# A change to a kernel

A Trainium2 kernel in Tile for eight cores. Each change is traced through the code before it is run; then its result is given, and at the end why.

## The inputs

From the reference program:

~~~python
D_MODEL = 1024
BATCH = 1
SEQ = 1024
DEPTH = 1
ATTN_W = D_MODEL // 2
N_ATTN_HEADS = 8
HEAD_DIM = ATTN_W // N_ATTN_HEADS
POOL_W = D_MODEL - ATTN_W
POOL_WINDOWS = (2, 4, 8, 16)
POOL_C = POOL_W // len(POOL_WINDOWS)
IN_COLS = 3 * ATTN_W + N_ATTN_HEADS + POOL_W
D_FF = 2816
CONV_W = 3
Q_BLOCK = 128
EPS = 1e-6
kernel_name = "hybrid_fox_pool_convffn_adaln"
_drawn_inputs = setup_float32
def setup_float32(seed: int = 0) -> dict:
    key = jax.random.key(0)
    ks = jax.random.split(key, 18)
    f32 = jnp.float32
    nrm = lambda k, shape, s: jax.random.normal(k, shape, f32) * s
    return {
        "x": nrm(ks[0], (BATCH, SEQ, D_MODEL), 1.0),
        "c": nrm(ks[1], (BATCH, D_MODEL), 1.0),
        "mod_w": nrm(ks[2], (DEPTH, D_MODEL, 6 * D_MODEL), 0.5 * D_MODEL ** -0.5),
        "mod_b": nrm(ks[3], (DEPTH, 6 * D_MODEL), 0.02),
        "norm1_g": 1.0 + nrm(ks[4], (DEPTH, D_MODEL), 0.02),
        "norm2_g": 1.0 + nrm(ks[5], (DEPTH, D_MODEL), 0.02),
        "w_in": nrm(ks[6], (DEPTH, D_MODEL, IN_COLS), D_MODEL ** -0.5),
        "b_f": jax.random.uniform(ks[7], (DEPTH, N_ATTN_HEADS), f32, 1.0, 6.0),
        "pool_w": nrm(ks[8], (DEPTH, len(POOL_WINDOWS), POOL_C, POOL_C), POOL_C ** -0.5),
        "pool_scale": 1.0 + nrm(ks[9], (DEPTH, POOL_W), 0.1),
        "w_out": nrm(ks[10], (DEPTH, ATTN_W + POOL_W, D_MODEL), (ATTN_W + POOL_W) ** -0.5),
        "ffn_up": nrm(ks[11], (DEPTH, D_MODEL, 2 * D_FF), D_MODEL ** -0.5),
        "ffn_conv_w": nrm(ks[12], (DEPTH, CONV_W, 2 * D_FF), CONV_W ** -0.5),
        "ffn_conv_b": nrm(ks[13], (DEPTH, 2 * D_FF), 0.02),
        "ffn_down": nrm(ks[14], (DEPTH, D_FF, D_MODEL), D_FF ** -0.5),
        "final_g": 1.0 + nrm(ks[15], (D_MODEL,), 0.02),
    }
def setup_float32(seed=0):
    import zlib
    import numpy as np
    out = dict(_drawn_inputs(seed))
    spreads = {}
    factors = {'norm1_g': 8.0, 'norm2_g': 8.0, 'pool_scale': 3.004, 'ffn_conv_b': 8.0, 'final_g': 2.855}
    for name, (base, spread) in spreads.items():
        noise = np.random.default_rng([zlib.crc32(name.encode()), seed]).standard_normal(out[name].shape)
        drawn = base * np.exp(spread * noise) if base else spread * noise
        out[name] = __import__('jax').numpy.asarray(drawn.astype(out[name].dtype))
    for name, factor in factors.items():
        out[name] = (out[name] * factor).astype(out[name].dtype)
    return out
def setup_inputs():
    return {k: jnp.asarray(v).astype(jnp.bfloat16) for k, v in setup_float32(0).items()}
~~~

## The kernel

This version passes the check below.

~~~python
import numpy as np
import ml_dtypes
from concourse import mybir
import concourse.bass as bass
from concourse.replica_groups import get_cc_xor_peer_info
BF = mybir.dt.bfloat16
F32 = mybir.dt.float32
A = mybir.AluOpType
AF = mybir.ActivationFunctionType
AX = mybir.AxisListType
G8 = [list(range(8))]
ALL = ("core_a", "core_b", "hbm")
NEG = -1.0e30
EPS = 1e-6
FT = ((0, 128), (128, 128), (256, 96))
def input_shard_spec():
    return {
        "w_out": (None, None, "core_a"),
        "ffn_down": (None, None, "core_a"),
        "final_g": ("core_a",),
    }
def _tables():
    k = np.arange(128)
    eye = np.eye(128, dtype=np.float32)
    sb = np.zeros((128, 384), np.float32)
    sb[:, 0:128] = eye
    sb[:, 128:256] = np.where(k[None, :] > k[:, None], NEG, 0.0)
    sb[:, 256:384] = np.where(k[:, None] > k[None, :], NEG, 0.0)
    sf = np.zeros((128, 384), np.float32)
    sf[:, 0:128] = eye
    sf[:, 128:256] = (k[:, None] <= k[None, :])
    sf[:, 256:384] = 1.0
    pb = np.zeros((8, 128, 272), np.float32)
    pf = np.zeros((8, 128, 10), np.float32)
    for r in range(8):
        w = (2, 4, 8, 16)[r // 2]
        d = k[None, :] - k[:, None]
        inside = (d >= 0) & (d < w)
        pb[r, :, 0:128] = inside / float(w) - eye
        pb[r, :, 128:256] = inside / np.minimum(k + 1, w)[None, :] - eye
        d2 = (k[None, :16] + 128) - k[:, None]
        pb[r, :, 256:272] = (d2 < w) / float(w)
        pf[r, :, 0] = 1.0 - r // 4
        pf[r, :, 1] = r // 4
        pf[r, :, 2 + r % 4] = 1.0
        pf[r, :, 6 + r % 4] = 1.0
    return sb.astype(ml_dtypes.bfloat16), sf, pb.astype(ml_dtypes.bfloat16), pf
def kernel(tc, ins, outs):
    nc = tc.nc
    ET = mybir.EngineType
    with tc.manual_schedule(engines={ET.PE, ET.Activation, ET.DVE, ET.SP, ET.Pool}):
        _body(tc, ins, outs)
def _body(tc, ins, outs):
    nc = tc.nc
    out = outs[0][0]
    n_sb, n_sf, n_pb, n_pf = _tables()
    t_sb = nc.inline_tensor(n_sb)
    t_sf = nc.inline_tensor(n_sf)
    t_pb = nc.inline_tensor(n_pb)
    t_pf = nc.inline_tensor(n_pf)
    SYNC = mybir.DependencyInfo(mybir.DependencyClass.Sync, mybir.DependencyReason.DATA)
    def after(later, earlier):
        tc.add_manual_dep(later.ins, earlier.ins.name, SYNC, reason="load order")
    x = ins["x"][0]
    mod_w = ins["mod_w"][0].rearrange("(k p) f -> p k f", p=128)
    w_in = ins["w_in"][0].rearrange("(k p) f -> p k f", p=128)
    w_out = ins["w_out"][0]
    up = ins["ffn_up"][0].rearrange("(k p) f -> p k f", p=128)
    dma = nc.sync.dma_start
    V, S, P, TE = nc.vector, nc.scalar, nc.gpsimd, nc.tensor
    from contextlib import ExitStack
    with ExitStack() as st:
        sb = st.enter_context(tc.sbuf_pool(name="sb", bufs=1))
        wk = st.enter_context(tc.sbuf_pool(name="wk", bufs=2))
        ps = st.enter_context(tc.psum_pool(name="ps", bufs=1))
        def mm_bank(shape=(128, 512), dtype=F32):
            return ps.tile(list(shape), dtype, name="mm", tag="mm", bufs=8)
        def T(name, shape, dtype=BF, tag=None):
            return sb.tile(list(shape), dtype, name=name, tag=tag or name)
        xn = T("xn", [128, 8, 1024], tag="b16a")
        xv = x.rearrange("(t p) f -> p t f", p=128)
        vec = T("vec", [29, 128])
        mbv = T("mbv", [2, 128])
        cst = T("cst", [128, 384])
        S.dma_start(out=vec[0:8, :], in_=ins["c"][:, :].rearrange("a (k p) -> (a k) p", p=128))
        S.dma_start(out=xn[:, 0, :], in_=xv[:, 0, :])
        S.dma_start(out=vec[8:16, :], in_=ins["norm1_g"][0:1, :].rearrange("a (k p) -> (a k) p", p=128))
        S.preload_act_table_set("natural_log_exp_and_others")
        dma(out=cst[:], in_=t_sb[:, :])
        pid = nc.sync.partition_id()
        mw1 = T("mw1", [128, 8, 256], tag="s4")
        for a in range(2):
            dma(out=mw1[:, 4 * a:4 * a + 4, :], in_=mod_w[:, 4 * a:4 * a + 4, bass.ds(pid * 256, 256)])
        mb = ins["mod_b"][0:1, :]
        dma(out=mbv[:], in_=mb[:, bass.ds(pid * 256, 256)].rearrange("a (k p) -> (a k) p", p=128))
        wvf = T("wvf", [128, 8, 65])
        wvs = T("wvs", [128, 8, 65])
        wus = T("wus", [128, 8, 64])
        wqk = T("wqk", [128, 8, 128])
        bf_b = T("bf_b", [128, 1])
        pwt = T("pwt", [128, 64])
        wug = T("wug", [128, 8, 128], tag="s2a")
        cfs = T("cfs", [128, 384], F32)
        dma(out=xn[:, 1, :], in_=xv[:, 1, :])
        dma(out=wvf[:, :, 0:64], in_=w_in[:, :, bass.ds(pid * 64 + 1024, 64)])
        dma(out=wvf[:, :, 64:65], in_=w_in[:, :, bass.ds(pid + 1536, 1)])
        dma(out=xn[:, 2, :], in_=xv[:, 2, :])
        gate0 = dma(out=xn[:, 3, :], in_=xv[:, 3, :])
        dma(out=bf_b[:], in_=ins["b_f"][0:1, bass.ds(pid, 1)].to_broadcast([128, 1]))
        dma(out=wqk[:, :, 0:64], in_=w_in[:, :, bass.ds(pid * 64, 64)])
        dma(out=wqk[:, :, 64:128], in_=w_in[:, :, bass.ds(pid * 64 + 512, 64)])
        dma(out=cfs[:], in_=t_sf[:, :])
        dma(out=wug[:], in_=w_in[:, :, bass.ds((pid // 2) * 128 + 1544, 128)])
        for t in range(4, 6):
            dma(out=xn[:, t, :], in_=xv[:, t, :])
        dma(out=pwt[:], in_=ins["pool_w"][0][bass.ds(pid // 2, 1), :, bass.ds((pid % 2) * 64, 64)].rearrange("a c d -> (a c) d"))
        for t in range(6, 8):
            dma(out=xn[:, t, :], in_=xv[:, t, :])
        dma(out=vec[24:28, :], in_=mb[:, bass.ds(pid * 512 + 2048, 512)].rearrange("a (k p) -> (a k) p", p=128))
        dma(out=vec[16:24, :], in_=ins["norm2_g"][0:1, :].rearrange("a (k p) -> (a k) p", p=128))
        for a in range(2):
            dma(out=vec[28:29, 64 * a:64 * a + 64], in_=ins["pool_scale"][0:1, bass.ds(pid * 64, 64)])
        cpb = T("cpb", [128, 272])
        dma(out=cpb[:], in_=t_pb[bass.ds(pid, 1), :, :].rearrange("a p f -> (a p) f"))
        cpf = T("cpf", [128, 10], F32)
        dma(out=cpf[:], in_=t_pf[bass.ds(pid, 1), :, :].rearrange("a p f -> (a p) f"))
        mw2 = T("mw2", [128, 8, 512], tag="b8")
        for a in range(2):
            dma(out=mw2[:, 4 * a:4 * a + 4, :], in_=mod_w[:, 4 * a:4 * a + 4, bass.ds(pid * 512 + 2048, 512)])
        wc = T("wc", [128, 8, 512])
        for a in range(2):
            dma(out=wc[64 * a:64 * a + 64, :, :], in_=w_out[512 * a:512 * a + 512, :].rearrange("(r p) f -> p r f", p=64))
        xo = T("xo", [128, 2, 512])
        rbp = pid % 4
        chp = pid // 4
        for h in range(2):
            dma(out=xo[:, h, :], in_=x[bass.ds(rbp * 128 + h * 512, 128), bass.ds(chp * 512, 512)])
        cwn = T("cwn", [8, 352])
        for gv in range(2):
            dma(out=cwn[3 * gv:3 * gv + 3, :], in_=ins["ffn_conv_w"][0][:, bass.ds(pid * 352 + gv * 2816, 352)])
            dma(out=cwn[6 + gv:7 + gv, :], in_=ins["ffn_conv_b"][0:1, bass.ds(pid * 352 + gv * 2816, 352)])
        wup = T("wup", [128, 8, 704])
        for a in range(4):
            for gv in range(2):
                gate2 = dma(out=wup[:, 2 * a:2 * a + 2, gv * 352:(gv + 1) * 352],
                    in_=up[:, 2 * a:2 * a + 2, bass.ds(pid * 352 + gv * 2816, 352)])
                if a == 1 and gv == 0:
                    wup_gate = gate2
        fgb = T("fgb", [128, 512])
        gate1 = dma(out=fgb[:], in_=ins["final_g"][:].unsqueeze(0).to_broadcast([128, 512]))
        wd = T("wd", [128, 3, 8, 512])
        dv = ins["ffn_down"][0].rearrange("(r c) f -> c r f", c=352)
        for i, (o, m) in enumerate(FT):
            for a in range(4):
                dma(out=wd[0:m, i, 2 * a:2 * a + 2, :], in_=dv[o:o + m, 2 * a:2 * a + 2, :])
        ident, maskS, maskT = cst[:, 0:128], cst[:, 128:256], cst[:, 256:384]
        identf, tri, onesf = cfs[:, 0:128], cfs[:, 128:256], cfs[:, 256:384]
        bandm, band0, bandh = cpb[:, 0:128], cpb[:, 128:256], cpb[:, 256:272]
        sel0, sel1, pmask = cpf[:, 0:1], cpf[:, 1:2], cpf[:, 2:10]
        mixg = [T(f"mixg{h}", [128, 8, 128]) for h in range(2)]
        m2g = T("m2g", [128, 8, 4], F32)
        x1g = [[T(f"x1g{h}{e}", [128, 8, 256]) for e in range(2)] for h in range(2)]
        sqg = [T(f"sqg{h}", [128, 8], F32) for h in range(2)]
        fg = [[T(f"fg{h}{i}", [128, 8, 128]) for i in range(3)] for h in range(2)]
        m1g = T("m1g", [128, 8, 2], F32)
        ygt = T("yg", [128, 2, 8, 258], F32, tag="yg")
        yg = [ygt[:, h] for h in range(2)]
        dsts = [ygt, m1g, m2g, *mixg, *x1g[0], *x1g[1], *sqg, *fg[0], *fg[1]]
        block = tc.collective(replica_groups=G8, shared_outs=[d[:] for d in dsts], sems=16)
        zz = T("zz", [128, 512])
        V.memset(zz[:], 0.0)
        cc = block.__enter__()
        s_m1, s_m2, s_mix0, s_mix1, s_x0, s_x1, s_q0, s_q1, s_y0, s_y1, *s_f = cc.sems
        late = {}
        ones_b = T("ones_b", [128, 1])
        V.memset(ones_b[:], 1.0)
        nhalf = T("nhalf", [128, 4], F32)
        P.memset(nhalf[:], -0.5)
        epst = T("epst", [128, 1], F32)
        P.memset(epst[:], EPS)
        qa = T("qa", [67, 1024])
        ka = T("ka", [67, 1024])
        va = T("va", [128, 8, 130])
        ONE2 = 1.0 + 16256.0 / 8388608.0
        def fills():
            P.memset(qa[64:67, :].bitcast(F32), ONE2)
            P.memset(va[:, :, 64:65], 1.0)
            P.memset(yg[0], 0.0)
            P.memset(yg[1], 0.0)
        def gather(dst, src, sem, pattern="R p f -> S p R f"):
            inc = cc.remote_dma_broadcast_einops(dst, src, remote_sem=sem, repeat=pattern)
            cc.wait_inc(sem, inc, acquire=[dst])
        def a2a(dst, src, sem):
            inc = cc.remote_dma_broadcast_einops(dst, src, remote_sem=sem, rearrange="R p S f -> S p R f")
            cc.wait_inc(sem, inc, acquire=[dst])
        def mean_eps(dst, ssq):
            V.tensor_scalar(out=dst, in0=ssq, scalar1=1.0 / 1024.0, scalar2=EPS, op0=A.mult, op1=A.add)
        def warm(n):
            for _ in range(n):
                wp = mm_bank()
                TE.matmul(wp[:], zz[:, 0:128], zz[:], start=True, stop=True)
        warm(5)
        ctp = mm_bank([128, 8], BF)
        TE.transpose(ctp[:], vec[0:8, :], ident[0:8, 0:8])
        cs = T("cs", [128, 8], F32)
        V.tensor_copy(out=cs[:], in_=ctp[:])
        ce = T("ce", [128, 8], F32)
        S.activation(out=ce[:], in_=cs[:], func=AF.Exp, scale=-1.0)
        V.tensor_scalar(out=ce[:], in0=ce[:], scalar1=1.0, scalar2=None, op0=A.add)
        V.reciprocal(out=ce[:], in_=ce[:])
        V.tensor_tensor(out=cs[:], in0=cs[:], in1=ce[:], op=A.mult)
        cact = T("cact", [128, 8, 2])
        V.tensor_copy(out=cact[:, :, 0], in_=cs[:])
        V.tensor_tensor(out=cact[:, :, 1], in0=cs[:], in1=cact[:, :, 0], op=A.subtract)
        def matvec(name, w, n, bias):
            p = mm_bank([128, n, 2])
            for i in range(n):
                for k in range(8):
                    TE.matmul(p[:, i, :], w[:, k, i * 128:(i + 1) * 128], cact[:, k, :], start=(k == 0), stop=(k == 7))
            m = T(name, [128, n], F32)
            first = V.tensor_tensor(out=m[:], in0=p[:, :, 0], in1=bias, op=A.add)
            if name == "m1":
                after(gate0, first)
            return m, V.tensor_tensor(out=m[:], in0=m[:], in1=p[:, :, 1], op=A.add)
        def keep(p, n):
            for _ in range(n):
                TE.matmul(p, zz[:, 0:128], zz[:, 0:p.shape[-1]], start=True, stop=True)
        vecT = T("vecT", [128, 29], F32)
        xT = T("xT", [128, 8, 1024], tag="b16b")
        ssx = T("ssx", [128, 8], F32)
        rsx = T("rsx", [128, 8], F32)
        rhl = T("rhl", [128, 8, 2])
        rsb = T("rsb", [128, 1024], F32)
        def x_tmm(t):
            tp = mm_bank([128, 1024], BF)
            for k in range(8):
                TE.transpose(tp[:, k * 128:(k + 1) * 128], xn[:, t, k * 128:(k + 1) * 128], ident)
            return tp
        def x_tev(t, tp):
            dst = xT[:, :, t * 128:(t + 1) * 128]
            src = tp[:].rearrange("p (k f) -> p k f", k=8)
            if t % 2:
                V.tensor_copy(out=dst, in_=src)
            else:
                S.copy(out=dst, in_=src)
        def x_transpose(t):
            x_tev(t, x_tmm(t))
        def x_gram(t):
            x_gram_b(t, x_gram_a(t))
        def x_gram_a(t):
            gp = mm_bank([128, 128])
            for k in range(8):
                v = xT[:, k, t * 128:(t + 1) * 128]
                TE.matmul(gp[:], v, v, start=(k == 0), stop=(k == 7))
            return gp
        def x_gram_b(t, gp):
            junk = wk.tile([128, 128], BF, name="junk", bufs=2)
            V.scalar_tensor_tensor(out=junk[:], in0=gp[:], scalar=1.0, in1=ident, op0=A.mult, op1=A.mult, accum_out=ssx[:, t:t + 1])
        def x_rstd(h):
            b = slice(4 * h, 4 * h + 4)
            mean_eps(rsx[:, b], ssx[:, b])
            S.activation(out=rsx[:, b], in_=rsx[:, b], func=AF.Ln)
            S.activation(out=rsx[:, b], in_=rsx[:, b], func=AF.Exp, scale=-0.5)
        def x_rstd_b(h):
            b = slice(4 * h, 4 * h + 4)
            V.tensor_copy(out=rhl[:, b, 0], in_=rsx[:, b])
            V.tensor_tensor(out=rhl[:, b, 1], in0=rsx[:, b], in1=rhl[:, b, 0], op=A.subtract)
        def x_rbc(h):
            rp = mm_bank()
            for j in range(4):
                for c in range(2):
                    TE.matmul(rp[:, j * 128:(j + 1) * 128], rhl[:, 4 * h + j, c:c + 1].to_broadcast([128, 128]), ident, start=(c == 0), stop=(c == 1))
            return rp
        def x_rbc_ev(h, rp):
            S.copy(out=rsb[:, h * 512:(h + 1) * 512], in_=rp[:])
        wuT = T("wuT", [128, 8, 128], tag="s2b")
        def pool_weights():
            tp = mm_bank([128, 1024], BF)
            for k in range(8):
                TE.transpose(tp[:, k * 128:(k + 1) * 128], wug[:, k, :], ident)
            return tp
        def pool_weights_a(tp):
            S.copy(out=wuT[:].rearrange("p k f -> p (k f)"), in_=tp[:])
        bu1 = T("bu1", [128, 2])
        bu = T("bu", [128, 64], F32)
        def pool_weights_b():
            bp = mm_bank([128, 1])
            for k in range(8):
                TE.matmul(bp[:], wuT_w(k), sh1[:, k:k + 1], start=(k == 0), stop=(k == 7))
            up_ = mm_bank([128, 8, 64])
            for k in range(8):
                TE.matmul(up_[:, k, :], wuT[:, k, :], pwt[:], start=True, stop=True)
            return bp, up_
        def pool_weights_ev(bp, up_):
            V.tensor_copy(out=bu1[:, 0:1], in_=bp[:])
            V.tensor_tensor(out=bu1[:, 1:2], in0=bp[:], in1=bu1[:, 0:1], op=A.subtract)
            V.tensor_tensor(out=wus[:], in0=up_[:], in1=a1[:].unsqueeze(2).to_broadcast([128, 8, 64]), op=A.mult)
        def pool_bias():
            bq = mm_bank([128, 64])
            for c in range(2):
                TE.matmul(bq[:], bu1[:, c:c + 1].to_broadcast([128, 128]), pwt[:], start=(c == 0), stop=(c == 1))
            V.tensor_copy(out=bu[:], in_=bq[:])
        def wuT_w(k):
            return wug[:, k, :]
        a1 = T("a1", [128, 8], F32)
        sh1 = T("sh1", [128, 8])
        bqk = T("bqk", [128, 1], F32)
        bq8 = T("bq8", [64, 1], F32)
        bvf = T("bvf", [128, 65], F32)
        def bias_qk():
            bqp = mm_bank([128, 1])
            for k in range(8):
                TE.matmul(bqp[:], wqk[:, k, :], sh1[:, k:k + 1], start=(k == 0), stop=(k == 7))
            V.tensor_copy(out=bqk[:], in_=bqp[:])
        def scale_qk():
            for k in range(8):
                if k in (1, 4):
                    S.mul(out=wqk[:, k, :], in_=wqk[:, k, :], mul=a1[:, k:k + 1])
                else:
                    (P if k % 2 else V).tensor_scalar(out=wqk[:, k, :], in0=wqk[:, k, :], scalar1=a1[:, k:k + 1], scalar2=None, op0=A.mult)
            V.tensor_scalar(out=bq8[:], in0=bqk[0:64, :], scalar1=0.125, scalar2=None, op0=A.mult)
        def scale_vf():
            V.tensor_tensor(out=wvs[:], in0=wvf[:], in1=a1[:].unsqueeze(2).to_broadcast([128, 8, 65]), op=A.mult)
        def bias_vf():
            bvp = mm_bank([128, 65])
            for k in range(8):
                TE.matmul(bvp[:], sh1[:, k:k + 1].to_broadcast([128, 128]), wvf[:, k, :], start=(k == 0), stop=(k == 7))
            V.tensor_copy(out=bvf[:], in_=bvp[:])
            V.tensor_tensor(out=bvf[:, 64:65], in0=bvf[:, 64:65], in1=bf_b[:], op=A.add)
        zf = T("zf", [128, 8], F32)
        lf = T("lf", [128, 9], F32)
        pre = T("pre", [128, 8], F32)
        P.memset(lf[:, 0:1], 0.0)
        fs = T("fs", [128, 8, 3])
        def qk_mm(h):
            tok = slice(h * 512, (h + 1) * 512)
            qp = mm_bank()
            for k in range(8):
                TE.matmul(qp[:], wqk[:, k, :], xT[:, k, tok], start=(k == 0), stop=(k == 7))
                if k == 3:
                    forget_b(h)
            forget_c(h)
            return qp
        def qk_evac(h, qp):
            tok = slice(h * 512, (h + 1) * 512)
            qt = wk.tile([128, 512], F32, name="qt", bufs=1)
            V.tensor_tensor(out=qt[:], in0=qp[:], in1=rsb[:, tok], op=A.mult)
            S.activation(out=qa[0:64, tok], in_=qt[0:64, :], func=AF.Identity, bias=bq8[:], scale=0.125)
            V.tensor_scalar(out=ka[0:64, tok], in0=qt[64:128, :], scalar1=bqk[64:128, :], scalar2=None, op0=A.add)
        def project(t, p, w):
            for k in range(8):
                TE.matmul(p[:, t % 4, :], xT[:, k, t * 128:(t + 1) * 128], w[:, k, :], start=(k == 0), stop=(k == 7))
        def scaled(h, p, name, n):
            z = wk.tile([128, 4, n], F32, name=name, tag="act", bufs=3)
            V.tensor_tensor(out=z[:], in0=p[:, :, 0:n], in1=rsx[:, 4 * h:4 * h + 4].unsqueeze(2).to_broadcast([128, 4, n]), op=A.mult)
            return z
        def zf_evac(h, p):
            b = slice(4 * h, 4 * h + 4)
            V.tensor_tensor(out=zf[:, b], in0=p[:, :, 64], in1=rsx[:, b], op=A.mult)
            V.tensor_tensor(out=zf[:, b], in0=zf[:, b], in1=bvf[:, 64:65].to_broadcast([128, 4]), op=A.add)
        def v_evac(h, p):
            b = slice(4 * h, 4 * h + 4)
            z = scaled(h, p, "zv", 64)
            P.tensor_tensor(out=va[:, b, 0:64], in0=z[:], in1=bvf[:, 0:64].unsqueeze(1).to_broadcast([128, 4, 64]), op=A.add)
        def u_mm(h, fill=0):
            p = mm_bank([128, 4, 64])
            keep(p[:].rearrange("p a b -> p (a b)"), fill)
            for t in range(4 * h, 4 * h + 4):
                project(t, p, wus)
            return p
        def u_evac(h, p):
            b = slice(4 * h, 4 * h + 4)
            z = scaled(h, p, "zu", 64)
            P.tensor_tensor(out=va[:, b, 65:129], in0=z[:], in1=bu[:].unsqueeze(1).to_broadcast([128, 4, 64]), op=A.add)
        def forget_a(h):
            b = slice(4 * h, 4 * h + 4)
            mn = wk.tile([128, 4], F32, name="mn")
            na = wk.tile([128, 4], F32, name="na")
            V.scalar_tensor_tensor(out=na[:], in0=zf[:, b], scalar=-1.0, in1=zf[:, b], op0=A.mult, op1=A.max)
            V.tensor_scalar(out=mn[:], in0=zf[:, b], scalar1=0.0, scalar2=None, op0=A.min)
            S.activation(out=na[:], in_=na[:], func=AF.Exp, scale=-1.0)
            S.activation(out=na[:], in_=na[:], func=AF.Ln, bias=1.0)
            return mn, na
        def forget_d(h, mn, na):
            V.tensor_tensor(out=lf[:, 4 * h + 1:4 * h + 5], in0=mn[:], in1=na[:], op=A.subtract)
            n = 4 * h + 4
            V.tensor_tensor_scan(out=pre[:, 0:n], data0=onesf[:, 0:n], data1=lf[:, 0:n], initial=0.0, op0=A.mult, op1=A.add)
        def forget_b(h):
            b = slice(4 * h, 4 * h + 4)
            fp = mm_bank([128, 4])
            TE.matmul(fp[:], tri, lf[:, 4 * h + 1:4 * h + 5], start=True, stop=False)
            TE.matmul(fp[:], onesf, pre[:, b], start=False, stop=True)
            nf = wk.tile([128, 4], F32, name="nf")
            V.tensor_scalar(out=fs[:, b, 0], in0=fp[:], scalar1=-1.0, scalar2=None, op0=A.mult)
            V.scalar_tensor_tensor(out=nf[:], in0=fp[:], scalar=-1.0, in1=fs[:, b, 0], op0=A.mult, op1=A.subtract)
            V.tensor_copy(out=fs[:, b, 1], in_=nf[:])
            V.tensor_tensor(out=fs[:, b, 2], in0=nf[:], in1=fs[:, b, 1], op=A.subtract)
        def forget_c(h):
            tp = mm_bank()
            for j in range(4):
                TE.matmul(tp[64:67, j * 128:(j + 1) * 128], fs[:, 4 * h + j, :], ident, start=True, stop=True)
            S.copy(out=ka[64:67, h * 512:(h + 1) * 512], in_=tp[64:67, :])
        mix = [T(f"mix{h}", [128, 2, 512]) for h in range(2)]
        mneg = T("mneg", [128, 8], F32)
        def pool_part(h):
            pp = mm_bank()
            for j in range(4):
                t = 4 * h + j
                TE.matmul(pp[64:128, j * 128:(j + 1) * 128], va[:, t, 65:129], band0 if t == 0 else bandm, start=True, stop=(t == 0))
                if t > 0:
                    TE.matmul(pp[64:128, j * 128:j * 128 + 16], va[:, t - 1, 65:129], bandh, start=False, stop=True)
            S.activation(out=mix[h][64:128, 0, :], in_=pp[64:128, :], func=AF.Identity, bias=0.0, scale=vecT[64:128, 28:29])
            P.tensor_copy(out=mix[h][64:128, 1, :], in_=mix[h][64:128, 0, :])
        sns = {}
        def s_rows(i, fill=0):
            n = (i + 1) * 128
            sns[i] = []
            mm = mneg[:, i:i + 1]
            if n > 512:
                part = wk.tile([128, 2], F32, name="part", bufs=4)
            for c, c0 in enumerate(range(0, n, 512)):
                c1 = min(n, c0 + 512)
                sn = mm_bank()
                if c == 0:
                    keep(sn[:], fill)
                TE.matmul(sn[:, 0:c1 - c0], qa[:, i * 128:(i + 1) * 128], ka[:, c0:c1], start=True, stop=c1 != n)
                if c1 == n:
                    TE.matmul(sn[:, i * 128 - c0:n - c0], ident, maskS, start=False, stop=True)
                V.tensor_reduce(out=mm if n <= 512 else part[:, c:c + 1], in_=sn[:, 0:c1 - c0], axis=AX.X, op=A.max, negate=True)
                sns[i].append((c0, c1, sn))
            if n > 512:
                V.tensor_tensor(out=mm, in0=part[:, 0:1], in1=part[:, 1:2], op=A.min)
        prs = {}
        at_done = []
        def s_exp(i):
            pr = prs[i] = wk.tile([128, 1024], BF, name="pr", tag="act", bufs=3)
            for c0, c1, sn in sns[i]:
                S.activation(out=pr[:, c0:c1], in_=sn[:, 0:c1 - c0], func=AF.Exp, bias=mneg[:, i:i + 1])
        def p_mm(i):
            tp = mm_bank([128, 8, 128], BF)
            for j in range(i + 1):
                TE.transpose(tp[:, j, :], prs[i][:, j * 128:(j + 1) * 128], ident)
            return tp
        def p_ev(i, tp, eng):
            h = i // 4
            if h not in late:
                late[h] = T(f"pT{h}", [128, 4, 4 * h + 4, 128], tag=("pT0", "b8")[h])
            pT = late[h][:, i % 4, 0:i + 1, :]
            prs[i] = pT
            if eng is V:
                V.tensor_copy(out=pT, in_=tp[:, 0:i + 1, :])
            else:
                S.copy(out=pT, in_=tp[:, 0:i + 1, :])
        def pv_mm(i, pv):
            for j in range(i + 1):
                TE.matmul(pv[:, i % 4, :], prs[i][:, j, :], va[:, j, 0:65], start=(j == 0), stop=(j == i))
        def pv_out(pv):
            rc = wk.tile([128, 4, 1], F32, name="rc")
            V.reciprocal(out=rc[:], in_=pv[:, :, 64:65])
            at = wk.tile([128, 4, 64], BF, name="at")
            at_done.append(V.tensor_tensor(out=at[:], in0=pv[:, :, 0:64], in1=rc[:].to_broadcast([128, 4, 64]), op=A.mult))
            return at
        def attn_mix(h, at):
            tps = [mm_bank([64, 512], BF) for _ in range(2)]
            for tp2 in tps:
                for qi in range(4):
                    TE.transpose(tp2[:, qi * 128:(qi + 1) * 128], at[:, qi, :], ident)
            S.copy(out=mix[h][0:64, 1, :], in_=tps[0][:])
            if h == 0:
                after(wup_gate, at_done[0])
            V.tensor_copy(out=mix[h][0:64, 0, :], in_=tps[1][:])
            a2a(mixg[h][:], mix[h][:].rearrange("p c (r f) -> p (c r) f", r=4), (s_mix0, s_mix1)[h])
        m2v = m2g[:].rearrange("p r i -> p (r i)")
        g1 = T("g1", [128, 4], F32)
        g2 = T("g2", [128, 4], F32)
        g2hl = T("g2hl", [128, 4, 2])
        a2o = T("a2o", [128, 4], F32)
        a2 = T("a2", [128, 8], F32)
        sh2 = T("sh2", [128, 8])
        def mod2():
            lo = wk.tile([128, 4], F32, name="lo")
            l2 = wk.tile([128, 4], F32, name="l2")
            V.tensor_scalar(out=lo[:], in0=m2v[:, 0:4], scalar1=sel0, scalar2=None, op0=A.mult)
            V.scalar_tensor_tensor(out=a2[:], in0=m2v[:, 16:24], scalar=1.0, in1=vecT[:, 16:24], op0=A.add, op1=A.mult)
            V.scalar_tensor_tensor(out=g1[:], in0=m2v[:, 4:8], scalar=sel1, in1=lo[:], op0=A.mult, op1=A.add)
            V.tensor_scalar(out=l2[:], in0=a2[:, 0:4], scalar1=sel0, scalar2=None, op0=A.mult)
            V.tensor_copy(out=sh2[:], in_=m2v[:, 8:16])
            V.scalar_tensor_tensor(out=a2o[:], in0=a2[:, 4:8], scalar=sel1, in1=l2[:], op0=A.mult, op1=A.add)
            l3 = wk.tile([128, 4], F32, name="l3")
            P.tensor_scalar(out=l3[:], in0=m2v[:, 24:28], scalar1=sel0, scalar2=None, op0=A.mult)
            P.tensor_scalar(out=g2[:], in0=m2v[:, 28:32], scalar1=sel1, scalar2=None, op0=A.mult)
            P.tensor_tensor(out=g2[:], in0=g2[:], in1=l3[:], op=A.add)
            P.tensor_copy(out=g2hl[:, :, 0], in_=g2[:])
            P.tensor_tensor(out=g2hl[:, :, 1], in0=g2[:], in1=g2hl[:, :, 0], op=A.subtract)
        def mod2_g2b():
            gp = mm_bank()
            g2b = late["g2b"] = T("g2b", [128, 512], F32, tag="s2a")
            for ct in range(4):
                for c in range(2):
                    TE.matmul(gp[:, ct * 128:(ct + 1) * 128], g2hl[:, ct, c:c + 1].to_broadcast([128, 128]), ident, start=(c == 0), stop=(c == 1))
            S.copy(out=g2b[:], in_=gp[:])
        def x_own():
            xoT = late["xoT"] = T("xoT", [128, 2, 4, 128], tag="s2b")
            for h in range(2):
                tp = mm_bank([128, 4, 128], BF)
                for ct in range(4):
                    TE.transpose(tp[:, ct, :], xo[:, h, ct * 128:(ct + 1) * 128], ident)
                S.copy(out=xoT[:, h, :, :], in_=tp[:])
        x1n = T("x1n", [128, 2, 512], F32, tag="s4")
        x1fs = [None, None]
        def mix_out(h):
            x1f = x1fs[h] = wk.tile([128, 4, 128], F32, name="x1f", bufs=2)
            x1b = wk.tile([128, 4, 128], BF, name="x1b", bufs=2)
            sq = wk.tile([128, 4, 128], BF, name="sq", bufs=2)
            sqs_[h] = sq
            sem = (s_x0, s_x1)[h]
            ops = []
            for ct in range(4):
                op = mm_bank([128, 128])
                for r in range(8):
                    TE.matmul(op[:], wc[:, r, ct * 128:(ct + 1) * 128], mixg[h][:, r, :], start=(r == 0), stop=(r == 7))
                ops.append(op)
            def evac(e):
                two = (2 * e, 2 * e + 1)
                for ct in two:
                    V.scalar_tensor_tensor(out=x1f[:, ct, :], in0=ops[ct][:], scalar=g1[:, ct:ct + 1], in1=late["xoT"][:, h, ct, :], op0=A.mult, op1=A.add)
                for ct in two:
                    V.tensor_scalar(out=x1b[:, ct, :], in0=x1f[:, ct, :], scalar1=a2o[:, ct:ct + 1], scalar2=None, op0=A.mult)
                S.activation(out=sq[:, two[0]:two[1] + 1, :], in_=x1f[:, two[0]:two[1] + 1, :], func=AF.Square)
                inc = cc.remote_dma_broadcast_einops(x1g[h][e][:], x1b[:, 2 * e:2 * e + 2, :].rearrange("p c f -> p (c f)"), remote_sem=sem, repeat="R p f -> S p R f")
                if e:
                    cc.wait_inc(sem, 2 * inc, acquire=[t[:] for t in x1g[h]])
            return evac
        sqs_ = [None, None]
        def mix_sq(h):
            sq = sqs_[h]
            sqp = mm_bank([128, 1])
            for ct in range(4):
                TE.matmul(sqp[:], sq[:, ct, :], ones_b[:], start=(ct == 0), stop=(ct == 3))
            sqs = wk.tile([128, 1], F32, name="sqs")
            V.tensor_copy(out=sqs[:], in_=sqp[:])
            gather(sqg[h][:].unsqueeze(2), sqs[:], (s_q0, s_q1)[h])
        def x1_nat(h):
            tp = mm_bank()
            for ct in range(4):
                TE.transpose(tp[:, ct * 128:(ct + 1) * 128], x1fs[h][:, ct, :], identf)
            S.copy(out=x1n[:, h, :], in_=tp[:])
        def ktile(h, k):
            return x1g[h][k % 4 // 2][:].rearrange("p (c r) (t f) -> p c t r f", c=2, t=2)[:, k // 4, k % 2]
        rbs = [None, None]
        def norm2_a(h):
            s4 = wk.tile([128, 4], F32, name="s4")
            V.tensor_tensor(out=s4[:], in0=sqg[h][:, 0:4], in1=sqg[h][:, 4:8], op=A.add)
            mean_eps(s4[:], s4[:])
            rb16 = rbs[h] = wk.tile([128, 4], BF, name="rb16")
            if h == 0:
                S.activation(out=s4[:], in_=s4[:], func=AF.Ln)
                S.activation(out=rb16[:], in_=s4[:], func=AF.Exp, scale=-0.5)
            else:
                P.tensor_tensor(out=rb16[:], in0=s4[:], in1=nhalf[:], op=A.pow)
        def norm2_b(h):
            rb16 = rbs[h]
            rp = mm_bank()
            for b in range(4):
                TE.matmul(rp[:, b * 128:(b + 1) * 128], rb16[:, b:b + 1].to_broadcast([128, 128]), ident, start=True, stop=True)
            rs = wk.tile([128, 512], BF, name="rs")
            S.copy(out=rs[:], in_=rp[:])
            for k in range(8):
                src = ktile(h, k)
                (P if k >= (4, 6)[h] else V).tensor_tensor(out=src, in0=src, in1=rs[:].rearrange("p (r f) -> p r f", r=4), op=A.mult)
        cwf = T("cwf", [128, 3, 8], F32)
        nb = T("nb", [128, 3, 2], F32)
        cbb = T("cbb", [128, 3, 2], F32)
        def ffn_consts(fill=0):
            cp = mm_bank([128, 3, 8], BF)
            bp = mm_bank([128, 3, 2])
            for i, (o, m) in enumerate(FT):
                TE.transpose(cp[0:m, i, :], cwn[:, o:o + m], ident[0:8, 0:8])
            for i, (o, m) in enumerate(FT):
                for gv in range(2):
                    for k in range(8):
                        TE.matmul(bp[0:m, i, gv:gv + 1], wup[:, k, gv * 352 + o:gv * 352 + o + m], sh2[:, k:k + 1], start=(k == 0), stop=(k == 7))
            return cp, bp
        bps = T("bps", [128, 3, 2], F32)
        def ffn_consts_b(cp, bp):
            at_ = late["a"] = T("a", [128, 3, 2, 1026], tag="b16b")
            for sl, m in ((slice(0, 2), 128), (slice(2, 3), 96)):
                V.tensor_copy(out=cwf[0:m, sl, :], in_=cp[0:m, sl, :])
            for sl, m in ((slice(0, 2), 128), (slice(2, 3), 96)):
                V.tensor_copy(out=bps[0:m, sl, :], in_=bp[0:m, sl, :])
            for sl, m in ((slice(0, 2), 128), (slice(2, 3), 96)):
                n = sl.stop - sl.start
                w = cwf[0:m, sl, :]
                P.tensor_scalar(out=nb[0:m, sl, :], in0=bps[0:m, sl, :], scalar1=-1.0, scalar2=None, op0=A.mult)
                P.tensor_tensor(out=cbb[0:m, sl, :], in0=w[:, :, 0:6:3], in1=w[:, :, 1:6:3], op=A.add)
                P.tensor_tensor(out=cbb[0:m, sl, :], in0=cbb[0:m, sl, :], in1=w[:, :, 2:6:3], op=A.add)
                P.tensor_tensor(out=cbb[0:m, sl, :], in0=cbb[0:m, sl, :], in1=bps[0:m, sl, :], op=A.mult)
                P.tensor_tensor(out=cbb[0:m, sl, :], in0=cbb[0:m, sl, :], in1=w[:, :, 6:8], op=A.add)
                P.tensor_copy(out=at_[0:m, sl, :, 0:2], in_=nb[0:m, sl, :].unsqueeze(3).to_broadcast([m, n, 2, 2]))
        cvs = {}
        def up_mm(h, i, gv, fill=0):
            o, m = FT[i]
            p = mm_bank()
            keep(p[:], fill)
            for k in range(8):
                TE.matmul(p[0:m, :], wup[:, k, gv * 352 + o:gv * 352 + o + m], ktile(h, k), start=(k == 0), stop=(k == 7))
            return p
        def up_part(h, gs, tiles, ks):
            for (i, gv), p in zip(gs, tiles):
                o, m = FT[i]
                for k in ks:
                    TE.matmul(p[0:m, :], wup[:, k, gv * 352 + o:gv * 352 + o + m], ktile(h, k), start=(k == 0), stop=(k == 7))
        def up_conv(h, i, gv, p):
            o, m = FT[i]
            a = late["a"][:, i, gv, :]
            s = 2 + h * 512
            S.copy(out=a[0:m, s:s + 512], in_=p[0:m, :])
            t0 = wk.tile([128, 512], BF, name="t0")
            S.activation(out=t0[0:m, :], in_=p[0:m, :], func=AF.Identity, bias=cbb[0:m, i, gv:gv + 1], scale=cwf[0:m, i, 3 * gv + 2:3 * gv + 3])
            t1 = wk.tile([128, 512], BF, name="t1")
            V.scalar_tensor_tensor(out=t1[0:m, :], in0=a[0:m, s - 1:s + 511], scalar=cwf[0:m, i, 3 * gv + 1:3 * gv + 2], in1=t0[0:m, :], op0=A.mult, op1=A.add)
            t2 = wk.tile([128, 512], BF, name=f"t2{gv}")
            V.scalar_tensor_tensor(out=t2[0:m, :], in0=a[0:m, s - 2:s + 510], scalar=cwf[0:m, i, 3 * gv:3 * gv + 1], in1=t1[0:m, :], op0=A.mult, op1=A.add)
            cvs[gv] = t2
        def up_act(h, i):
            o, m = FT[i]
            th = wk.tile([128, 512], BF, name="th")
            S.activation(out=th[0:m, :], in_=cvs[0][0:m, :], func=AF.Silu)
            at = wk.tile([128, 2, 512], BF, name="act", tag="act", bufs=3)
            V.tensor_tensor(out=at[0:m, 0, :], in0=th[0:m, :], in1=cvs[1][0:m, :], op=A.mult)
            P.tensor_copy(out=at[0:m, 1, :], in_=at[0:m, 0, :])
            a2a(fg[h][i][0:m], at[0:m].rearrange("p c (r f) -> p (c r) f", r=4), s_f[3 * h + i])
        def ffn_up(h, i):
            for gv in range(2):
                up_conv(h, i, gv, up_mm(h, i, gv))
            up_act(h, i)
        CUT = ((0, 320), (320, 192))
        yos = [None, None]
        def down_part(h, e, p, tiles):
            c0, n_ = CUT[e]
            for i in tiles:
                m = FT[i][1]
                for r in range(8):
                    TE.matmul(p[:, 0:n_], fg[h][i][0:m, r, :], wd[0:m, i, r, c0:c0 + n_], start=(i == 0 and r == 0), stop=(i == 2 and r == 7))
        def down_ev(h, e, p):
            c0, n_ = CUT[e]
            c = slice(c0, c0 + n_)
            if e == 0:
                yos[h] = wk.tile([128, 258], F32, name="yo", bufs=2)
                late["x2"] = wk.tile([128, 512], F32, name="x2", bufs=1)
            yo, x2 = yos[h], late["x2"]
            V.tensor_tensor(out=x2[:, c], in0=p[:, 0:n_], in1=late["g2b"][:, c], op=A.mult)
            V.tensor_tensor(out=x2[:, c], in0=x2[:, c], in1=x1n[:, h, c], op=A.add)
            junk = wk.tile([128, 384], BF, name="junk2", bufs=1)
            S.activation(out=junk[:, 0:n_], in_=x2[:, c], func=AF.Square, accum_out=yo[:, 256 + e:257 + e])
            V.tensor_tensor(out=yo[:, c0 // 2:(c0 + n_) // 2].bitcast(BF), in0=x2[:, c], in1=fgb[:, c], op=A.mult)
            if e:
                to_root(h, yo)
        def to_root(h, yo):
            arrivals = {}
            for arm in tc.SwitchCoreId([mybir.EngineType.Pool], n=512):
                rank = arm.logical % 8
                root = arm.logical - rank
                if root not in arrivals:
                    arrivals[root] = sum(get_cc_xor_peer_info(root + r, r, node_id_4=arm.node_id_4).peer_dma_mask.bit_count() for r in range(8))
                to = get_cc_xor_peer_info(arm.logical, rank, node_id_4=arm.node_id_4)
                cc.remote_dma(yg[h][:, rank, :], yo[:], remote_sem=(s_y0, s_y1)[h], pid=to.peer_pid, routing_id=to.peer_routing_id, dma_engine_mask=to.peer_dma_mask)
                if rank == 0:
                    cc.wait_inc((s_y0, s_y1)[h], arrivals[root], acquire=[yg[h]])
        def final(h):
            rs = wk.tile([128, 4], F32, name="rsf")
            V.tensor_reduce(out=rs[:], in_=yg[h][:, :, 256:258].rearrange("p (c r) e -> p r c e", c=2), axis=AX.XY, op=A.add)
            S.activation(out=rs[:], in_=rs[:], func=AF.Ln, scale=1.0 / 1024.0, bias=epst[:])
            S.activation(out=rs[:], in_=rs[:], func=AF.Exp, scale=-0.5)
            for n, r in enumerate((0, 4, 1, 5, 2, 6, 3, 7)):
                y = yg[h][:, r, 0:256].bitcast(BF)
                o = late["o"][:, h, r % 4, r // 4, :]
                if r in (2, 6):
                    S.mul(out=o, in_=y, mul=rs[:, r % 4:r % 4 + 1])
                else:
                    V.tensor_scalar(out=o, in0=y, scalar1=rs[:, r % 4:r % 4 + 1], scalar2=None, op0=A.mult)
                t = h * 512 + (r % 4) * 128
                if n < 2:
                    dma(out=out[t:t + 128, (r // 4) * 512:(r // 4) * 512 + 512], in_=o)
                elif n % 2:
                    dma(out=out[t:t + 128, :], in_=late["o"][:, h, r % 4, :, :].rearrange("p c f -> p (c f)"))
        warm(6)
        btp = mm_bank([128, 2], BF)
        TE.transpose(btp[:], mbv[:], ident[0:2, 0:2])
        mbT = T("mbT", [128, 2], F32)
        V.tensor_copy(out=mbT[:], in_=btp[:])
        m1, m1w = matvec("m1", mw1, 2, mbT[:])
        gather(m1g[:], m1[:], s_m1)
        fills()
        x_transpose(0)
        vtp = mm_bank([128, 16], BF)
        TE.transpose(vtp[:], vec[0:16, :], ident[0:16, 0:16])
        V.tensor_copy(out=vecT[:, 0:16], in_=vtp[:])
        x_transpose(1)
        x_gram(0)
        warm(2)
        x_transpose(2)
        gp1 = x_gram_a(1)
        m1v = m1g[:].rearrange("p r i -> p (r i)")
        V.scalar_tensor_tensor(out=a1[:], in0=m1v[:, 8:16], scalar=1.0, in1=vecT[:, 8:16], op0=A.add, op1=A.mult)
        V.tensor_copy(out=sh1[:], in_=m1v[:, 0:8])
        scale_vf()
        vp0 = mm_bank([128, 4, 65])
        project(0, vp0, wvs)
        project(1, vp0, wvs)
        x_gram_b(1, gp1)
        tp3 = x_tmm(3)
        x_tev(3, tp3)
        project(2, vp0, wvs)
        gp2 = x_gram_a(2)
        bias_vf()
        x_gram_b(2, gp2)
        bias_qk()
        gp3 = x_gram_a(3)
        scale_qk()
        x_gram_b(3, gp3)
        x_rstd(0)
        project(3, vp0, wvs)
        pw0 = pool_weights()
        x_rstd_b(0)
        zf_evac(0, vp0)
        rp = x_rbc(0)
        mn, na = forget_a(0)
        x_rbc_ev(0, rp)
        v_evac(0, vp0)
        forget_d(0, mn, na)
        pool_weights_a(pw0)
        qp = qk_mm(0)
        tp4 = x_tmm(4)
        pw = pool_weights_b()
        qk_evac(0, qp)
        x_tev(4, tp4)
        tp5 = x_tmm(5)
        TE.transpose((vtp := mm_bank([128, 29], BF))[:], vec[:, :], ident[0:29, 0:29])
        pool_weights_ev(*pw)
        for i in range(4):
            s_rows(i)
            s_exp(i)
        V.tensor_copy(out=vecT[:, 16:29], in_=vtp[:, 16:29])
        up0 = u_mm(0)
        pool_bias()
        u_evac(0, up0)
        pt = [p_mm(0), p_mm(1)]
        p_ev(0, pt[0], V)
        p_ev(1, pt[1], V)
        m2, m2w = matvec("m2", mw2, 4, vecT[:, 24:28])
        gather(m2g[:], m2[:], s_m2)
        pt = p_mm(2)
        p_ev(2, pt, S)
        pt = p_mm(3)
        p_ev(3, pt, V)
        tp6 = x_tmm(6)
        pv = mm_bank([128, 4, 65])
        for i in range(4):
            pv_mm(i, pv)
        x_tev(6, tp6)
        pool_part(0)
        at0 = pv_out(pv)
        gp4 = x_gram_a(4)
        attn_mix(0, at0)
        x_tev(5, tp5)
        tp7 = x_tmm(7)
        S.copy(out=xT[:, :, 896:1024], in_=tp7[:].rearrange("p (k f) -> p k f", k=8))
        x_gram_b(4, gp4)
        gp6 = x_gram_a(6)
        gp5 = x_gram_a(5)
        x_gram_b(6, gp6)
        x_gram_b(5, gp5)
        mod2()
        vp1 = mm_bank([128, 4, 65])
        for t in range(4, 7):
            project(t, vp1, wvs)
        x_own()
        x_gram(7)
        project(7, vp1, wvs)
        x_rstd(1)
        x_rstd_b(1)
        zf_evac(1, vp1)
        mn, na = forget_a(1)
        ev = mix_out(0)
        ev(0)
        rp = x_rbc(1)
        x_rbc_ev(1, rp)
        forget_d(1, mn, na)
        ev(1)
        v_evac(1, vp1)
        qp = qk_mm(1)
        mix_sq(0)
        wd_gate = cc.last_trigger
        after(gate1, wd_gate)
        up1 = u_mm(1, 2)
        qk_evac(1, qp)
        u_evac(1, up1)
        s_rows(4)
        s_exp(4)
        norm2_a(0)
        s_rows(5)
        s_rows(6)
        cp, bp = ffn_consts()
        norm2_b(0)
        s_exp(5)
        p0, p1 = mm_bank(), mm_bank()
        gs = ((0, 0), (0, 1))
        s_rows(7)
        ffn_consts_b(cp, bp)
        up_part(0, gs, (p0, p1), range(4))
        p_ev(4, p_mm(4), S)
        s_exp(6)
        p_ev(5, p_mm(5), S)
        up_part(0, gs, (p0, p1), range(4, 8))
        s_exp(7)
        p_ev(6, p_mm(6), V)
        S.preload_act_table_set("silu_and_others")
        pv = mm_bank([128, 4, 65])
        pv_mm(4, pv)
        pv_mm(5, pv)
        pv_mm(6, pv)
        p_ev(7, p_mm(7), V)
        p2 = mm_bank()
        up_part(0, ((1, 0),), (p2,), range(4))
        pool_part(1)
        pv_mm(7, pv)
        up_part(0, ((1, 0),), (p2,), range(4, 8))
        at1 = pv_out(pv)
        attn_mix(1, at1)
        p3 = up_mm(0, 1, 1)
        up_conv(0, 0, 0, p0)
        x1_nat(0)
        ev = mix_out(1)
        ev(0)
        ev(1)
        p4 = mm_bank()
        up_part(0, ((2, 0),), (p4,), range(6))
        mix_sq(1)
        up_part(0, ((2, 0),), (p4,), range(6, 8))
        up_conv(0, 0, 1, p1)
        up_act(0, 0)
        up_conv(0, 1, 0, p2)
        p5 = up_mm(0, 2, 1)
        mod2_g2b()
        x1_nat(1)
        norm2_a(1)
        up_conv(0, 1, 1, p3)
        norm2_b(1)
        up_act(0, 1)
        up_conv(0, 2, 0, p4)
        up_conv(0, 2, 1, p5)
        up_act(0, 2)
        ffn_up(1, 0)
        ffn_up(1, 1)
        ffn_up(1, 2)
        S.preload_act_table_set("natural_log_exp_and_others")
        late["o"] = T("o", [128, 2, 4, 2, 512], tag="b16a")
        for h in range(2):
            for e in range(2):
                d = mm_bank()
                down_part(h, e, d, (0, 1, 2))
                down_ev(h, e, d)
        final(0)
        final(1)
        block.__exit__(None, None, None)
~~~

## The check

Each version is built for the chip and then run in the instruction-level simulator with its race detector on. The run must end, and the outputs must be finite and agree with the reference within bounds. A version can fail by a data race, a semaphore race, a deadlock, NaN or inf, wrong values, a read of memory that it has not written, or a refusal by the build. The simulator fills memory that was never written with NaN and refuses most reads of bytes that still belong to an earlier tile. Tile gives a tile its slot at its first write; tiles of one tag take their slots in the order in which the code first writes them, while other ready work may be reordered; a deadlock over slots is found when the kernel is built.

## Change 1, to the kernel above

~~~diff
--- before.py
+++ after.py
@@ -550,24 +550,26 @@
         rbs = [None, None]
         def norm2_a(h):
             s4 = wk.tile([128, 4], F32, name="s4")
-            V.tensor_tensor(out=s4[:], in0=sqg[h][:, 0:4], in1=sqg[h][:, 4:8], op=A.add)
-            mean_eps(s4[:], s4[:])
+            P.tensor_tensor(out=s4[:], in0=sqg[h][:, 0:4], in1=sqg[h][:, 4:8], op=A.add)
+            P.tensor_scalar(out=s4[:], in0=s4[:], scalar1=1.0 / 1024.0, scalar2=EPS, op0=A.mult, op1=A.add)
             rb16 = rbs[h] = wk.tile([128, 4], BF, name="rb16")
             if h == 0:
                 S.activation(out=s4[:], in_=s4[:], func=AF.Ln)
                 S.activation(out=rb16[:], in_=s4[:], func=AF.Exp, scale=-0.5)
             else:
                 P.tensor_tensor(out=rb16[:], in0=s4[:], in1=nhalf[:], op=A.pow)
-        def norm2_b(h):
+        def norm2_b(h, fill=0):
             rb16 = rbs[h]
             rp = mm_bank()
+            keep(rp[:], fill)
             for b in range(4):
                 TE.matmul(rp[:, b * 128:(b + 1) * 128], rb16[:, b:b + 1].to_broadcast([128, 128]), ident, start=True, stop=True)
-            rs = wk.tile([128, 512], BF, name="rs")
+            rs = rbs[h] = wk.tile([128, 512], BF, name="rs")
             S.copy(out=rs[:], in_=rp[:])
-            for k in range(8):
+        def norm2_mul(h, eng, ks):
+            for k in ks:
                 src = ktile(h, k)
-                (P if k >= (4, 6)[h] else V).tensor_tensor(out=src, in0=src, in1=rs[:].rearrange("p (r f) -> p r f", r=4), op=A.mult)
+                eng.tensor_tensor(out=src, in0=src, in1=rbs[h][:].rearrange("p (r f) -> p r f", r=4), op=A.mult)
         cwf = T("cwf", [128, 3, 8], F32)
         nb = T("nb", [128, 3, 2], F32)
         cbb = T("cbb", [128, 3, 2], F32)
@@ -793,41 +795,50 @@
         mix_sq(0)
         wd_gate = cc.last_trigger
         after(gate1, wd_gate)
-        up1 = u_mm(1, 2)
+        cp, bp = ffn_consts()
         qk_evac(1, qp)
-        u_evac(1, up1)
-        s_rows(4)
-        s_exp(4)
-        norm2_a(0)
+        ffn_consts_b(cp, bp)
+        s_rows(4, 3)
         s_rows(5)
         s_rows(6)
-        cp, bp = ffn_consts()
+        norm2_a(0)
         norm2_b(0)
+        norm2_mul(0, P, range(3))
+        up1 = u_mm(1)
+        s_exp(4)
+        s_rows(7)
+        t4 = p_mm(4)
         s_exp(5)
         p0, p1 = mm_bank(), mm_bank()
         gs = ((0, 0), (0, 1))
-        s_rows(7)
-        ffn_consts_b(cp, bp)
-        up_part(0, gs, (p0, p1), range(4))
-        p_ev(4, p_mm(4), S)
+        up_part(0, gs, (p0, p1), range(2))
         s_exp(6)
-        p_ev(5, p_mm(5), S)
-        up_part(0, gs, (p0, p1), range(4, 8))
+        u_evac(1, up1)
+        norm2_mul(0, P, (3,))
+        p_ev(4, t4, V)
+        t5 = p_mm(5)
+        p_ev(5, t5, V)
         s_exp(7)
-        p_ev(6, p_mm(6), V)
+        norm2_mul(0, V, range(4, 8))
         S.preload_act_table_set("silu_and_others")
+        t6 = p_mm(6)
+        up_part(0, gs, (p0, p1), range(2, 4))
+        p_ev(6, t6, V)
         pv = mm_bank([128, 4, 65])
         pv_mm(4, pv)
         pv_mm(5, pv)
+        t7 = p_mm(7)
+        p_ev(7, t7, V)
+        pool_part(1)
+        up_part(0, gs, (p0, p1), range(4, 7))
         pv_mm(6, pv)
-        p_ev(7, p_mm(7), V)
+        pv_mm(7, pv)
+        at1 = pv_out(pv)
+        up_part(0, gs, (p0, p1), range(7, 8))
         p2 = mm_bank()
-        up_part(0, ((1, 0),), (p2,), range(4))
-        pool_part(1)
-        pv_mm(7, pv)
-        up_part(0, ((1, 0),), (p2,), range(4, 8))
-        at1 = pv_out(pv)
+        up_part(0, ((1, 0),), (p2,), range(2))
         attn_mix(1, at1)
+        up_part(0, ((1, 0),), (p2,), range(2, 8))
         p3 = up_mm(0, 1, 1)
         up_conv(0, 0, 0, p0)
         x1_nat(0)
@@ -845,8 +856,10 @@
         mod2_g2b()
         x1_nat(1)
         norm2_a(1)
+        norm2_b(1, 6)
+        norm2_mul(1, P, (6, 7))
+        norm2_mul(1, V, range(6))
         up_conv(0, 1, 1, p3)
-        norm2_b(1)
         up_act(0, 1)
         up_conv(0, 2, 0, p4)
         up_conv(0, 2, 1, p5)
~~~

### Trace

1. The hunks in order.
   - `norm2_a`: the sum and the mean go from V to P (`s4`, `sqg[h]`).
   - `norm2_b`: gains `fill`, with `keep(rp[:], fill)` in its own `mm` bank. `rbs[h]` is rebound from `rb16` to `rs`, and the multiplies move to `norm2_mul(h, eng, ks)`.
   - Main sequence: `ffn_consts` and `ffn_consts_b` move up, around `qk_evac(1, qp)`. `u_mm(1)` moves down, behind `norm2_a(0)`, `norm2_b(0)` and `norm2_mul(0, P, range(3))`, and loses its two fills. `s_rows(4)` gains three.
   - `u_evac(1)`, the `s_exp`, `p_mm`, `p_ev` and `pv_mm` calls, `pool_part(1)` and the `up_part` ranges are interleaved anew. Tags touched: `mm`, `act`, `b16b` (through `a`), `b8` (through `pT1`).
   - Last hunk: `norm2_b(1, 6)` and its multiplies move before `up_conv(0, 1, 1, p3)`.

2. New operands of `norm2_a`. `P.tensor_tensor` reads `sqg[h]` and writes `s4`; `P.tensor_scalar` updates `s4` in place. All are SBUF, so the rule that GpSimd has no PSUM access is met. `sqg[h]` arrives through `gather(...)` in `mix_sq(h)`, whose `cc.wait_inc` acquires it, and `mix_sq(0)` is still earlier. Legal and written.

3. Is the rebound `rbs[h]` read under the wrong meaning? `norm2_b` takes `rb16 = rbs[h]` first and uses it in the four matmuls; only then does `rs = rbs[h] = wk.tile([128, 512], ...)` rebind it. Both `norm2_mul(0, ...)` and `norm2_mul(1, ...)` follow their `norm2_b`. They see a [128, 512] tile, as `rearrange("p (r f) -> p r f", r=4)` needs.

4. Does a matmul read an unscaled `ktile(0, k)`?
   - P scales k = 0..2, then 3; V scales 4..7.
   - `up_part(0, gs, ..., range(2))` comes after P's 0..2, `range(2, 4)` after P's 3, and `range(4, 7)` and `range(7, 8)` after V's 4..7.
   - For `p0` and `p1` the ranges 0-2, 2-4, 4-7, 7-8 cover k once each, with `start` at 0 and `stop` at 7. `p2` gets 0-2 and 2-8.
   - Each group owns its bank, so no other start clears its bits. Values hold.

5. `mm` banks, eight slots, counting tiles that still await release in code order.
   - `qp`, `cp`, `bp`: 3, all freed by `qk_evac` and `ffn_consts_b`.
   - `s_rows(4)`, `(5)`, `(6)`: two each, 6. `rp` makes 7 and `S.copy` frees it. `up1` makes 7.
   - `s_exp(4)` frees two, 5. `s_rows(7)` gives 7 and `t4` 8.
   - `s_exp(5)` frees two, 6; `p0` and `p1` make 8.
   - `s_exp(6)`, `u_evac`, `p_ev(4)` bring it to 4. `t5` makes 5, then 4; `s_exp(7)` leaves 2.
   - Later peaks are lower until `mix_out(1)`: `p1`, `p2`, `p3` and four outputs, 7.
   The peak is exactly eight, each release earlier in code than the demand. Banks alone do not block.

6. Tag `act`, three slots: pr4, pr5, pr6, `zu`, pr7, in first-write order. `zu` needs pr4 released, and `t4 = p_mm(4)` precedes `u_evac(1, up1)`. pr7 needs pr5 or `zu` released, and both `u_evac(1, up1)` and `t5 = p_mm(5)` precede `s_exp(7)`. The `at` tile of `up_act(0, 0)` needs any one slot released, and `p_mm(6)`, which releases pr6, is earlier. `pT1` shares `b8` with `mw2`, last read in `matvec("m2", ...)` far earlier.

7. Moving `ffn_consts_b` ahead of `u_mm(1)`: what does it write first? It declares `late["a"] = T("a", [128, 3, 2, 1026], tag="b16b")`. The other tile of that tag is `xT = T("xT", [128, 8, 1024], tag="b16b")`, and pool `sb` has `bufs=1`. So `a` has no slot until `xT` is released, which depends on every accessor of `xT`.

8. Which accessors of `xT` remain after `ffn_consts_b` in the new order? `qk_mm(1)` and the `vp1` projections are earlier. But `up1 = u_mm(1)` now comes later, and it calls `project(t, p, wus)` for t = 4..7, with `xT[:, k, t * 128:(t + 1) * 128]` as the stationary operand. Before the change, `u_mm(1, 2)` stood ahead of `ffn_consts_b`. The first write of `a` is `P.tensor_copy(out=at_[0:m, sl, :, 0:2], ...)`, on the Pool queue, so that copy must wait for PE to finish `u_mm(1)`.

9. Could that wait simply resolve later? Run the queues in code order.
   - Pool: the `at_` copy, then `s4` in `norm2_a(0)`, then `norm2_mul(0, P, range(3))`.
   - ACT: Ln and Exp of `s4` into `rb16`.
   - PE: `s_rows(4..6)`, then the `norm2_b(0)` matmuls on `rb16`, then `u_mm(1)`.
   The `at_` copy waits for `u_mm(1)`. `u_mm(1)` sits behind `norm2_b(0)` on PE, which needs `rb16`, which needs `s4`, which sits behind the `at_` copy on Pool. The cycle closes. Moving the `s4` work from V to P is what completes it: on V, `s4` would not queue behind the copy.

10. Does reordering break the cycle? The body runs under `tc.manual_schedule(engines={ET.PE, ET.Activation, ET.DVE, ET.SP, ET.Pool})`, which names all five engines, so the written order should hold on each queue. A scheduler free to hoist `norm2_a(0)` over the stalled copy could escape. The builder's code is not printed, so this is the remaining doubt. The Trainium skill's page on the PSUM buffer says GpSimd's queue is strict FIFO and matmuls start and complete in program order, so the chip will not reorder them itself.

11. Remaining places. `ffn_consts` needs all of `wup`, whose gated load waits on `at_done[0]`, already issued. `norm2_b(1, 6)` puts its fills in `rp`, and each later `start=True` matmul overwrites its own 128 columns. The multiplies for h = 1 cover k = 6, 7 on P and 0..5 on V before `ffn_up(1, 0)`. Nothing further.

12. Weighing: values, banks and the `act` tag hold. The `b16b` slot does not: `a` is first written while a reader of `xT` is still ahead, behind a PE matmul that depends on Pool work behind that same write. In the written order this is certain on every core and should be found when the kernel is built. The forecast is a deadlock.

Verdict before the run: it deadlocks (chance of passing: 8 in 100).

### Result

The version deadlocked.

~~~text
concourse.bass_interp.DeadlockException: Deadlock detected!
Tile a_1040 (needed by I-1050, InstTensorCopy from kernel.py::601) is waiting for a slot of tag 'b16b' of pool 'sb' (bufs=1); all of that tag's slots are held by xT_247.
If the tiles on a line above must be live at the same time, raise bufs= for their tag or give some of them another tag.
Core 0, ins I-1051, InstTensorScalarPtr from kernel.py::596 deadlocked waiting for instruction I-1050, InstTensorCopy from kernel.py::601 to start in instruction I-1051
Core 0, ins I-1052, InstTensorTensor from kernel.py::597 deadlocked waiting for instruction I-1051, InstTensorScalarPtr from kernel.py::596 to start in instruction I-1052
Core 0, ins I-1053, InstTensorTensor from kernel.py::598 deadlocked waiting for instruction I-1052, InstTensorTensor from kernel.py::597 to complete in instruction I-1053
Core 0, ins I-1054, InstTensorTensor from kernel.py::599 deadlocked waiting for instruction I-1053, InstTensorTensor from kernel.py::598 to complete in instruction I-1054
Core 0, ins I-1055, InstTensorTensor from kernel.py::600 deadlocked waiting for instruction I-1054, InstTensorTensor from kernel.py::599 to complete in instruction I-1055
Core 0, ins I-1056, InstTensorCopy from kernel.py::601 deadlocked waiting for instruction I-1051, InstTensorScalarPtr from kernel.py::596 to complete in instruction I-1056
Core 0, ins I-1056, InstTensorCopy from kernel.py::601 deadlocked waiting for instruction I-1055, InstTensorTensor from kernel.py::600 to start in instruction I-1056
Core 0, ins I-1088, InstTensorTensor from kernel.py::553 deadlocked waiting for instruction I-1056, InstTensorCopy from kernel.py::601 to start in instruction I-1088
Core 0, ins I-1089, InstTensorScalarPtr from kernel.py::554 deadlocked waiting for instruction I-1088, InstTensorTensor from kernel.py::553 to complete in instruction I-1089
Core 0, ins I-1091, InstActivation from concourse/ke
~~~

## Trying a fix

Steps 7 to 9 found it: I-1050 (line 601) needs a slot of 'b16b' for a_1040, held by xT_247, and I-1088 (line 553) queues behind it. Only the pad copy needs the slot, so that copy alone should follow `up1 = u_mm(1)`; the constants stay early.

~~~diff
--- before.py
+++ after.py
@@ -586,5 +586,4 @@
         bps = T("bps", [128, 3, 2], F32)
         def ffn_consts_b(cp, bp):
-            at_ = late["a"] = T("a", [128, 3, 2, 1026], tag="b16b")
             for sl, m in ((slice(0, 2), 128), (slice(2, 3), 96)):
                 V.tensor_copy(out=cwf[0:m, sl, :], in_=cp[0:m, sl, :])
@@ -592,5 +591,4 @@
                 V.tensor_copy(out=bps[0:m, sl, :], in_=bp[0:m, sl, :])
             for sl, m in ((slice(0, 2), 128), (slice(2, 3), 96)):
-                n = sl.stop - sl.start
                 w = cwf[0:m, sl, :]
                 P.tensor_scalar(out=nb[0:m, sl, :], in0=bps[0:m, sl, :], scalar1=-1.0, scalar2=None, op0=A.mult)
@@ -599,4 +597,8 @@
                 P.tensor_tensor(out=cbb[0:m, sl, :], in0=cbb[0:m, sl, :], in1=bps[0:m, sl, :], op=A.mult)
                 P.tensor_tensor(out=cbb[0:m, sl, :], in0=cbb[0:m, sl, :], in1=w[:, :, 6:8], op=A.add)
+        def ffn_pad():
+            at_ = late["a"] = T("a", [128, 3, 2, 1026], tag="b16b")
+            for sl, m in ((slice(0, 2), 128), (slice(2, 3), 96)):
+                n = sl.stop - sl.start
                 P.tensor_copy(out=at_[0:m, sl, :, 0:2], in_=nb[0:m, sl, :].unsqueeze(3).to_broadcast([m, n, 2, 2]))
         cvs = {}
@@ -806,4 +808,5 @@
         norm2_mul(0, P, range(3))
         up1 = u_mm(1)
+        ffn_pad()
         s_exp(4)
         s_rows(7)
~~~

The copy into `a` now follows the last reader of `xT`, and `s4` and the first three P multiplies stand ahead of it on Pool, so PE reaches `u_mm(1)` without it. The pad still precedes `up_conv(0, 0, 0, p0)`. Banks are unchanged, with a peak of exactly eight, and the `act` order is unchanged. The remaining risk is a second slot cycle or race hidden by this one; a recount of the queues finds none. Chance of passing: 86 in 100.

The patched version passed the check.

The run confirms that the cycle is gone and that no second fault stood behind it in the check; the patched version was not run on a chip. The patch cures the fault. It gives up only the early place of the pad copy, which had to wait for `xT` anyway; the early `ffn_consts`, the two evacuations, the other constants and the `s4` work on P stay.

## Why change 1 failed

By the check's description, a tile gets its slot at its first write. With `bufs=1`, that write waits for every accessor of the tile that holds the slot, so nothing those accessors need may be queued behind it.

Before the change three things protected these lines: `u_mm(1, 2)` stood ahead of `ffn_consts_b(cp, bp)`, so did `norm2_a(0)`, and the `s4` work ran on V, off the Pool queue that carries the copy.

On a chip. The build stops while the instructions are being ordered, so no program exists and nothing reaches a chip.

The trace in hindsight. Steps 7 to 9 decided it, and they hold. The message confirms the slot and the Pool half of the chain through I-1089; the ACT and PE half is cut off in the print, so it rests on the code. Step 10 left open whether the builder might reorder out of the cycle under `manual_schedule`; the result settles that it did not. The patched version passes with `s4` still on P, which bears out that the place of the first write of `a` was enough to break the loop.

To carry over. When work is reordered around a single-slot tag, check that no accessor of the old tile, and nothing that such an accessor waits for, directly or through other engines, sits behind the new tile's first write on that write's engine, especially after ops have moved to that engine. An accessor on another engine may come later in the code than that write, as long as nothing it waits for leads back to the write.
